# A change to a kernel

A Trainium2 kernel in raw Bass. Each change is traced through the code before it is run; then its result is given, and at the end why.

## The inputs

From the reference program:

~~~python
D_MODEL = 1024
BATCH = 1
SEQ = 512
DEPTH = 2
F32 = jnp.float32
GRID_W = 64
HEAD_DIM = 64
BRANCH_WIDTH = 256
N_BRANCHES = 4
LN_EPS = 1e-5
RMS_EPS = 1e-6
HY_WIDTH = 256
HY_ORDER = 2
HY_POS_EMB = 33
HY_FILT_HID = 64
HY_TARGET = 1e-2
HY_SHORT_DECAY_PCT = 0.3
HY_LONG_DECAY_PCT = 1.5
DIL_GROUPS = ((128, 1), (512, 4), (2048, 16))
DIL_N_GROUPS = 3
DIL_HEADS_PER_GROUP = 4
DIL_N_HEADS = DIL_N_GROUPS * DIL_HEADS_PER_GROUP
DIL_WIDTH = DIL_N_HEADS * HEAD_DIM
DIL_BLOCK = 128
S5_WIDTH = 256
S5_GROUP = 16
S5_N_GROUPS = S5_WIDTH // S5_GROUP
S5_STATE = 64
S5_DT_MIN = 1e-3
S5_DT_MAX = 1e-1
GQA_HEADS = 4
GQA_KV_HEADS = 2
GQA_WIDTH = GQA_HEADS * HEAD_DIM
GQA_KV_WIDTH = GQA_KV_HEADS * HEAD_DIM
GQA_BLOCK = 128
ROPE_THETA = 10000.0
IN_SPLITS = (3 * HY_WIDTH, 3 * DIL_WIDTH, S5_WIDTH, GQA_WIDTH, GQA_KV_WIDTH, GQA_KV_WIDTH, N_BRANCHES * D_MODEL)
N_IN = sum(IN_SPLITS)
N_EXPERTS = 16
EC_CAPACITY = 2
EXPERT_FF = 1024
DN_ALPHA = (2 * DEPTH) ** 0.25
~~~

## The kernel

This version passes the check below. Parts that the changes do not touch are left out, as marked.

~~~python
import math
from contextlib import ExitStack
import numpy as np
import concourse.bass as bass
from concourse import mybir
F32 = mybir.dt.float32
F32R = mybir.dt.float32r
ALU = mybir.AluOpType
ACT = mybir.ActivationFunctionType
AX = mybir.AxisListType
P = 128
SEQ, DM, DEPTH = 512, 1024, 2
NT = SEQ // P
ND = DM // P
HD = 64
HYW, S5W = 256, 256
DILH, GROUPS, SLOTS = 12, 3, 4
# ... lines 18 to 20 left out
CW = 256
# ... lines 22 to 27 left out
FIRST_CHUNKS = [S50, GQ0, GK0, HY0, HY0 + 1, HY0 + 2]
SECOND_CHUNKS = list(range(DQ0, S50))
BRANCHES = [0, 2, 1, 3]
GATE_CHUNKS = [GATE0 + 4 * b + q for b in BRANCHES for q in range(4)]
RING = 4
SLOTS_E = 8
WB = 2
SPLIT_CHUNKS = SECOND_CHUNKS + GATE_CHUNKS
OUT_CHUNKS = DM // CW
N_FIRST, N_SECOND, N_GATE = len(FIRST_CHUNKS), len(SECOND_CHUNKS), len(GATE_CHUNKS)
PER_LAYER = N_FIRST + N_SECOND + N_GATE + OUT_CHUNKS
# ... lines 39 to 84 left out
        self.eng, self.sem, self.n = eng, sem, 0
# ... lines 86 to 108 left out
for _step, _i in FIRST_STEPS:
    UNIT_NAMES += {
        "mlp": [("mlp", _i)],
        "filter": [("filter", _i, 0), ("filter", _i, 1)],
        "norm": [("norm",)],
        "spectrum": [("spectrum", _i, 0), ("spectrum", _i, 1)],
        "nyquist": [("nyquist",)],
        "tokens": [("tokens", _i)],
        "forward": [("forward", _i, f) for f in range(NT)],
        "back": [("back", _i, c) for c in range(2)],
# ... lines 119 to 121 left out
SECOND_STEPS = [("split", 0), ("split", 1)] + [("halves", _c) for _c in range(ND)] + [("table", 8), ("rms", 0)]
# ... lines 123 to 132 left out
SECOND_STEPS += [("project", 8), ("output", 15), ("values", 8), ("split", 2 * N_SECOND), ("split", 2 * N_SECOND + 1), ("gelu", 0), ("glu", 0), ("glu", 1)]
HEADS = [g * SLOTS + s for s in range(SLOTS) for g in range(GROUPS)]
UNITS = []
for _n in range(DILH + GQH):
    UNITS += [(_n, None)] if _n < DILH and HEADS[_n] >= SLOTS else [(_n, _b) for _b in range(NT)]
N_UNITS = len(UNITS)
UNITS_BY = [sum(1 for _u in UNITS if _u[0] <= _n) for _n in range(DILH + GQH)]
N_DIL = UNITS_BY[DILH - 1]
GATE_UNITS = [_w for _w in range(2, N_DIL - 2) if _w % 3 != 0] + list(range(N_DIL + 1, N_UNITS, 2))
ATTEND_STEPS = []
for _w in range(N_UNITS + 2):
    if _w < N_UNITS:
        ATTEND_STEPS.append(("scores", _w))
    if _w < 2:
        ATTEND_STEPS += [("move", 2 * _w), ("move", 2 * _w + 1)]
    if _w in GATE_UNITS:
        _g = GATE_UNITS.index(_w)
        ATTEND_STEPS += [("gate", _g), ("split", _g + 2)]
    if 1 <= _w <= N_UNITS:
        ATTEND_STEPS.append(("turn", _w - 1))
    if _w >= 2:
        ATTEND_STEPS.append(("mix", _w - 2))
        _n = UNITS[_w - 2][0]
        if _n < DILH and _n % GROUPS == GROUPS - 1:
            ATTEND_STEPS.append(("combine", _n // GROUPS))
    if _w == N_DIL + 4:
        ATTEND_STEPS += [("features", (1, 0)), ("features", (1, 1))]
_gates = len(GATE_UNITS)
for _i in range(_gates, 2 * N_GATE):
# ... lines 162 to 167 stand in the diff
    g = {k: np.asarray(v) for k, v in inputs.items()}
    L = DEPTH
    d = {k: g[k] for k in ("ln_in_g", "ln_in_b", "w_in", "hy_w1", "hy_w2", "hy_w3", "w_branch", "w_out",
                           "ln1_g", "ln1_b", "router_w", "exp_w_gate", "exp_w_up", "exp_w_down", "ln2_g", "ln2_b")}
    d["x"] = g["x"][0]
    cols = lambda a: a.reshape(L, -1, P).transpose(0, 2, 1)
    d["hy_cols"] = np.stack([g["hy_freq"][:, 0], g["hy_freq"][:, 1], g["hy_b1"], g["hy_b2"]], -1)
    d["hy_conv"] = np.stack([cols(g["hy_conv_w"][:, 0]), cols(g["hy_conv_w"][:, 1]), cols(g["hy_conv_w"][:, 2]),
                             cols(g["hy_conv_b"])], -1)
    d["hy_bias_row"] = g["hy_bias"].reshape(L, 512)
    d["s5_dcol"] = cols(g["s5_d"])
    d["s5_glu_bcol"] = cols(g["s5_glu_b"])
    d["s5_glu_w"] = g["s5_glu_w"]
    tiles = lambda a: a.reshape(L, 2, 2, 4, P).transpose(0, 4, 2, 1, 3).reshape(L, P, S5_TILES)
    dt = np.repeat(g["s5_log_dt"][..., None], HD, axis=-1)
    d["s5_par"] = np.stack([tiles(g["s5_lam_re"]), tiles(g["s5_lam_im"]), tiles(dt)], 2).transpose(0, 1, 2, 3)
    bt = np.zeros((L, S5_TILES, P, 2, P), np.float32)
    ct = np.zeros((L, P, 2, S5_TILES, 32), np.float32)
    for part, (b, c) in enumerate(((g["s5_b_re"], g["s5_c_re"]), (g["s5_b_im"], g["s5_c_im"]))):
        for n in range(S5_TILES):
            jc, dr, jj = n // 8, n % 8 // 4, n % 4
# ... lines 189 to 195 left out
def build(nc, A, out, stage=99, depth=DEPTH):
    ctx = ExitStack()
    sems = []
    def sem(name):
        s = ctx.enter_context(nc.semaphore(name))
        sems.append(s)
        return s
    K = 1024
    class Area:
        def __init__(self, base, end):
            self.base, self.end = base, end
        def take(self, name, shape, dtype=F32):
            n = (4 * int(np.prod(shape[1:])) + 31) // 32 * 32
            a = nc.alloc_sbuf_tensor_at(name, shape, dtype, offset=FLOOR + self.base)
            self.base += n
            assert self.base <= self.end, (name, self.base, self.end)
            return a
    FLOOR = (nc.sbuf_base + 31) // 32 * 32
    END = 207 * K
    assert FLOOR + END <= nc.sbuf_usable_end
    m = Area(0, END)
    hT = m.take("hT", [P, ND, SEQ])
    ring = m.take("ring", [P, RING, ND, CW])
    ident = m.take("ident", [P, P])
    y_at = m.base
# ... lines 221 to 233 left out
    base = m.base
# ... lines 235 to 247 left out
    s5_end = m.base
# ... lines 249 to 254 left out
    z0_at = m.base
    z0 = m.take("z0", [P, NT, HYW])
    x1 = m.take("x1", [P, NT, HYW])
    share = m.base
    m = Area(z0_at, share)
# ... lines 260 to 262 left out
    m = Area(share, END)
# ... lines 264 to 274 left out
    m = Area(share, END)
# ... lines 276 to 278 left out
    prod = nc.alloc_sbuf_tensor_at("prod", [P, 4, NT, HYW], F32, offset=FLOOR + share)
    assert m.base <= END
    m = Area(s5_end, END - 8 * K)
# ... lines 282 to 285 left out
    kg = m.take("kg", [P, SEQ])
    attend_at = m.base
    gnorm = m.take("gnorm", [P, 6 * HD])
    rcos = m.take("rcos", [P, NT, HD])
    rsin = m.take("rsin", [P, NT, HD])
    gluw = m.take("gluw", [P, 2, S5W])
    glub = m.take("glub", [P, 2])
    ra_at = m.base
    ra = m.take("ra", [P, NT, 6 * HD])
    rb = m.take("rb", [P, NT, 6 * HD])
    vt = m.take("vt", [P, 2, SEQ])
    m = Area(ra_at, END - 8 * K)
    zg = m.take("zg", [P, 2, SEQ])
    zs = m.take("zs", [P, 2, SEQ])
    m = Area(0, 16 * K)
    h_lower = m.take("h_lower", [P, ND, SEQ], F32R)
    h_upper0 = Area(END - 8 * K, END).take("h_upper0", [P, ND // 2, SEQ], F32R)
    h_upper1 = Area(y_at + 8 * K, y_at + 16 * K).take("h_upper1", [P, ND // 2, SEQ], F32R)
    m = Area(16 * K, 48 * K)
    graw = m.take("graw", [P, 2, ND, CW])
    gsplit = m.take("gsplit", [P, 2, 2, ND, P], F32R)
# ... lines 307 to 313 stand in the diff
    m = Area(attend_at, END - 8 * K)
    pT = m.take("pT", [P, 2, SEQ])
    wb = m.take("wb", [P, WB, 2, CW])
    th = m.take("th", [P, 2, SEQ])
    term = m.take("term", [P, SEQ])
    yt = m.take("yt", [P, NT, 256])
    obuf = m.take("obuf", [P, 3, 4, HD])
    low = m.take("low", [P, 64])
    ssum = m.take("ssum", [P, 64])
# ... lines 323 to 328 stand in the diff
    accx = m.take("accx", [P, NT, DM])
    ering = [m.take(f"ering{i}", [P, 4, DM]) for i in range(6)]
    ering.append(nc.alloc_sbuf_tensor_at("ering6", [P, 4, DM], F32, offset=FLOOR))
    ering.append(nc.alloc_sbuf_tensor_at("ering7", [P, 4, DM], F32, offset=FLOOR + y_at))
    lng = m.take("lng", [P, DM])
    lnb = m.take("lnb", [P, DM])
    lnst = m.take("lnst", [P, NT, 12])
    lnmv = m.take("lnmv", [P, NT, 2])
    lnrs = m.take("lnrs", [P, NT])
    lnsh = m.take("lnsh", [P, NT])
    rmax = m.take("rmax", [P, NT])
    rw = m.take("rw", [P, ND, NE])
    m = Area(y_at, y_at + 16 * K)
    affT = m.take("affT", [NE, SEQ])
    work = m.take("work", [NE, SEQ])
    gt = m.take("gt", [NE, SEQ])
    eq = m.take("eq", [NE, SEQ])
    top8 = m.take("top8", [NE, 8])
    left = m.take("left", [NE, 1])
    m = Area(16 * K, 48 * K)
    xs = m.take("xs", [P, ND, P])
# ... lines 350 to 357 left out
    acc = ctx.enter_context(nc.psum_tensor("acc", [P, 2, 512], F32))
    pair = ctx.enter_context(nc.psum_tensor("pair", [P, 2, 512], F32))
# ... lines 360 to 362 left out
    acc_full, acc_free = sem("acc_full"), sem("acc_free")
# ... lines 364 to 381 left out
    glu_in = sem("glu_in")
    rms_sum = sem("rms_sum")
    rms_root = sem("rms_root")
    rope_done = sem("rope_done")
    heads_full = sem("heads_full")
    heads_free = sem("heads_free")
    glu_z = sem("glu_z")
    glu_full = sem("glu_full")
    glu_gate = sem("glu_gate")
    glu_out = sem("glu_out")
    low_done = sem("low_done")
    exp_done = sem("exp_done")
    turn_full = sem("turn_full")
    turn_out = sem("turn_out")
    mix_full = sem("mix_full")
    score_full = sem("score_full")
    comb_arg = sem("comb_arg")
    comb_exp = sem("comb_exp")
    gate_out = sem("gate_out")
    side_full = sem("side_full")
    side_free = sem("side_free")
# ... lines 403 to 408 stand in the diff
             self.stored) = self.all = [sem(name + n) for n in ("_loaded", "_var", "_root", "_scale", "_normed",
                                                                "_product", "_out", "_full", "_free", "_stored")]
    norm_1, norm_2 = Norm("norm_1"), Norm("norm_2")
    dve_link5 = sem("dve_link5")
    x_in = sem("x_in")
    consts = sem("consts")
    rw_in = sem("rw_in")
    route_full = sem("route_full")
    route_arg = sem("route_arg")
    route_exp = sem("route_exp")
    route_soft = sem("route_soft")
    route_turned = sem("route_turned")
    aff_out = sem("aff_out")
    pos_ready = sem("pos_ready")
    pos_turned = sem("pos_turned")
    pos_out = sem("pos_out")
    slots_in = sem("slots_in")
    gather_full = sem("gather_full")
    xs_out = sem("xs_out")
    pgT_full = sem("pgT_full")
    pgT_out = sem("pgT_out")
    spread_full = sem("spread_full")
    spread_free = sem("spread_free")
    hid_out = sem("hid_out")
    silu_out = sem("silu_out")
    oute_out = sem("oute_out")
    hidT_full = sem("hidT_full")
    hidT_out = sem("hidT_out")
    chosen = sem("chosen")
    b_in = [sem(f"b_in{i}") for i in range(2)]
    far_in = [sem(f"far_in{i}") for i in range(2)]
# ... lines 440 to 449 stand in the diff
                                                    spread_free, hid_out, silu_out, oute_out, hidT_full, hidT_out, chosen]
    C = A["const"]
    def chunk_arrived(eng, n):
        eng.wait_ge(ring_in[n % RING], 16 * (n // RING + 1))
    def b_load(sp, l, n):
        if n >= 2:
            sp.wait_ge(bu_full, n - 1)
        sp.dma_start(bT[:, n % 2], A["s5_b"][l, n]).then_inc(b_in[n % 2], 16)
    def ring_loads(sp, l, first, count):
        for n in range(first, first + count):
            if n >= RING:
                sp.wait_ge(acc_full, 2 * (n - RING + 1))
            src = A["w_in"][l].rearrange("(c p) n -> p c n", p=P)[:, :, FIRST_CHUNKS[n] * CW:(FIRST_CHUNKS[n] + 1) * CW]
            sp.dma_start(ring[:, n % RING], src).then_inc(ring_in[n % RING], 16)
    def raw_load(sp, l, m):
        if m < 2:
            last = max(n for n in range(N_FIRST) if n % RING == m)
            sp.wait_ge(acc_full, 2 * last + 2)
        else:
            sp.wait_ge(split_low, 2 * (m - 2) + 2)
        c = SPLIT_CHUNKS[m]
        src = A["w_in"][l].rearrange("(c p) n -> p c n", p=P)[:, :, c * CW:(c + 1) * CW]
        sp.dma_start(graw[:, m % 2], src).then_inc(graw_in[m % 2], 16)
    def raw_half(g):
        return graw[:, g // 2 % 2, :, g % 2 * P:(g % 2 + 1) * P]
    def split_upper(act, g):
        act.wait_ge(graw_in[g // 2 % 2], 16 * (g // 4 + 1))
        if g >= 2:
            act.wait_ge(acc_full, 2 * N_FIRST + g - 1)
        act.activation(gsplit[:, g % 2, 0], raw_half(g), ACT.Copy).then_inc(split_up, 1)
    def split_lower(eng, g):
        eng.wait_ge(split_up, g + 1)
        eng.tensor_tensor(gsplit[:, g % 2, 1], raw_half(g), gsplit[:, g % 2, 0], ALU.subtract).then_inc(split_low, 1)
    def three_passes(pe, out_, a, b, first, last):
        pe.matmul(out_, a[0], b[0], start=first, stop=False)
        pe.matmul(out_, a[0], b[1], start=False, stop=False)
        return pe.matmul(out_, a[1], b[0], start=False, stop=last)
    def split_features(pe, g, uppers):
        for c in range(ND):
            if g == 0:
                pe.wait_ge(halves_low, c + 1)
            w = [gsplit[:, g % 2, part, c, :] for part in range(2)]
# ... lines 492 to 504 stand in the diff
                           start=(c == 0), stop=(c == ND - 1))
        return mm
    def project_tokens(pe, n, j):
        for q in range(2):
            t = 2 * j + q
            for c in range(ND):
                mm = pe.matmul(acc[:, j, q * CW:(q + 1) * CW], hT[:, c, t * P:(t + 1) * P],
                               ring[:, n % RING, c, :], start=(c == 0), stop=(c == ND - 1))
        return mm
    def project(pe, n, by_tokens):
        chunk_arrived(pe, n)
        for j in range(2):
            if n >= 1:
                pe.wait_ge(acc_free, 2 * (n - 1) + j + 1)
            mm = (project_tokens if by_tokens else project_features)(pe, n, j)
            mm.then_inc(acc_full, 1)
    def apart(a):
        return a.rearrange("p (m t) -> p t m", t=NT)
    def s5_inputs(pe, n):
        jc, d = n // 8, n % 8 // 4
# ... lines 525 to 540 left out
    def s5_turns(act, n):
        if n >= 1:
            act.wait_ge(tabled, n)
        act.activation(turn[:, :], iota[:, :], ACT.Copy, scale=par[:, 7, n:n + 1]).then_inc(turned, 1)
# ... lines 545 to 551 left out
    def s5_fractions(dve, n, link):
# ... lines 553 to 555 left out
        link(dve.tensor_scalar(frac[:, :], turn[:, :], ROUND, ROUND, ALU.add, ALU.subtract))
        dve.tensor_tensor(frac[:, :], turn[:, :], frac[:, :], ALU.subtract).then_inc(fracted, 1)
    def s5_scan(dve, n, link):
# ... lines 559 to 566 left out
        link(dve.tensor_tensor(rot[:, 0, 1], rot[:, 0, 1], rot[:, 1, 0], ALU.subtract))
# ... lines 568 to 576 left out
        dve.tensor_tensor(xx[:, 0], rot[:, 0, 0], rot[:, 1, 1], ALU.subtract)
# ... lines 578 to 598 left out
    def first_programs(l, block):
# ... lines 600 to 635 left out
        def _(act):
# ... lines 637 to 645 left out
            for step, i in FIRST_STEPS:
                if step == "project":
                    for j in range(2):
                        act.wait_ge(acc_full, 2 * i + j + 1)
                        if i == 0:
                            ins = act.activation(uT[:, j, :], acc[:, j, :], ACT.Copy)
                        elif i <= 2:
                            ins = act.activation(gtok[:, 2 * j:2 * j + 2, (i - 1) * CW:i * CW],
                                                 acc[:, j, :].rearrange("p (q n) -> p q n", q=2), ACT.Copy)
                        else:
# ... lines 656 to 658 left out
                            ins = act.activation(hyT[:, 2 * (i - 3) + j, 1:SEQ + 1], acc[:, j, :], ACT.Copy)
# ... lines 660 to 678 left out
                elif step == "spectrum":
                    act.wait_ge(kre_raw, i + 1)
                    link(act.activation(kre[:, i, :], kre[:, i, :], ACT.Copy, scale=wf[:, i:i + 1]))
                    if i == 3:
                        act.sem_inc(kre_ready, 1)
                elif step == "tokens":
                    bank = unit_full(act, ("tokens", i))
                    dst = (z0, x1)[i // 2][:, 2 * (i % 2):2 * (i % 2) + 2, :]
                    ins = act.activation(dst, bank.rearrange("p (q n) -> p q n", q=2), ACT.Copy)
                    unit_read(act, link, ins, ("tokens", i))
                    act.sem_inc(tokens_out, 1)
                elif step == "forward":
                    for f in range(NT):
# ... lines 692 to 694 left out
                        ins = act.activation(spec[:, f, :, :], bank.rearrange("p (q n) -> p q n", q=2), ACT.Copy)
# ... lines 696 to 698 left out
        def _(dve):
# ... lines 700 to 707 left out
            link(dve.tensor_scalar(pr(8), pr(7), ROUND, ROUND, ALU.add, ALU.subtract))
            link(dve.tensor_tensor(pr(7), pr(7), pr(8), ALU.subtract))
# ... lines 710 to 727 left out
            link(dve.tensor_tensor(pr(15), pr(15), pr(9), ALU.subtract))
# ... lines 729 to 738 left out
            link.mark(dve.tensor_tensor(cr, r4[0], r4[1], ALU.subtract))
            link(dve.scalar_tensor_tensor(ci, r4[2], -1.0, r4[3], ALU.mult, ALU.subtract))
            for step, i in FIRST_STEPS:
# ... lines 742 to 748 left out
                elif step == "mlp":
# ... lines 750 to 754 left out
                    link(dve.tensor_scalar(sq[0:HD, 1, :], sq[0:HD, 0, :], ROUND, ROUND, ALU.add, ALU.subtract))
                    dve.tensor_tensor(sq[0:HD, 1, :], sq[0:HD, 0, :], sq[0:HD, 1, :], ALU.subtract).then_inc(mlp_arg, 1)
                elif step == "filter":
# ... lines 758 to 768 left out
                    link(dve.tensor_tensor(fb[:, i, :], fa[:, i, :], bwd[:, :], ALU.subtract))
# ... lines 770 to 819 left out
                elif step == "product":
# ... lines 821 to 832 left out
                    link.mark(dve.tensor_tensor(prod[:, 0], prod[:, 0], prod[:, 1], ALU.subtract))
# ... lines 834 to 933 left out
    def second_block(l):
        with nc.Block() as block:
            @block.sync
            def _(sp):
# ... lines 938 to 942 left out
                for m in range(2, N_SECOND + 2):
# ... lines 944 to 947 left out
            def _(pool):
                for g in range(2 * N_SECOND + 2):
# ... lines 950 to 955 left out
            def _(act):
                link = Link(act, act_link2)
                for step, i in SECOND_STEPS:
                    if step == "project":
                        for j in range(2):
                            act.wait_ge(acc_full, 2 * (N_FIRST + i) + j + 1)
                            c = i
                            if c < 3:
# ... lines 964 to 966 left out
                                link.mark(act.activation(tiles(qd[0:HD, 2 * (2 * c + j), :]), apart(acc[0:HD, j, :]), ACT.Copy, scale=-(HD ** -0.5)))
                                ins = act.activation(tiles(qd[HD:P, 2 * (2 * c + j) + 1, :]), apart(acc[HD:P, j, :]), ACT.Copy, scale=-(HD ** -0.5))
                            elif c == 3:
                                ins = act.activation(kd[:, j, :], acc[:, j, :], ACT.Copy)
                            elif c < 6:
                                ins = act.activation(kd[:, 2 * (c - 3) + j, :].rearrange("p (t m) -> p t m", t=NT), apart(acc[:, j, :]), ACT.Copy)
                            else:
                                if c > 6:
                                    act.wait_ge(values_full, 2 * (c - 7) + j + 1)
                                ins = act.activation(vt[:, j, :], acc[:, j, :], ACT.Copy)
                            ins.then_inc(acc_free, 1)
                            if 2 * i + j + 2 < 2 * N_SECOND:
                                split_upper(act, 2 * i + j + 2)
                    elif step == "halves":
                        act.activation((h_upper0, h_upper1)[i // 4][:, i % 4, :], hT[:, i, :], ACT.Copy).then_inc(halves_up, 1)
# ... lines 982 to 989 left out
                    elif step == "heads":
# ... lines 991 to 993 left out
                        if i < 2:
                            link.mark(act.activation(qg[0:HD, i, :], misc[0:HD, i % 2, :], ACT.Copy, scale=-(HD ** -0.5)))
                            ins = act.activation(qg[HD:P, i + 2, :], misc[HD:P, i % 2, :], ACT.Copy, scale=-(HD ** -0.5))
                        else:
                            ins = act.activation(kg[:, :], misc[:, i % 2, :], ACT.Copy)
                        ins.then_inc(heads_free, 1)
                    elif step == "values":
                        for j in range(2):
                            act.wait_ge(values_full, 2 * (i - 6) + j + 1)
                            at = (i - 6) * CW + j * P
                            act.activation(vd[:, :, at:at + P], misc[:, j, :].rearrange("p (t n) -> p t n", t=NT), ACT.Copy).then_inc(values_out, 1)
# ... lines 1005 to 1014 left out
            def _(dve):
                link = Link(dve, dve_link2)
                for step, i in SECOND_STEPS:
# ... lines 1018 to 1024 left out
                    elif step == "halves":
                        dve.wait_ge(halves_up, i + 1)
                        dve.tensor_tensor(h_lower[:, i, :], hT[:, i, :], (h_upper0, h_upper1)[i // 4][:, i % 4, :], ALU.subtract).then_inc(halves_low, 1)
# ... lines 1028 to 1065 left out
            def _(pe):
                for step, i in SECOND_STEPS:
                    if step == "project":
                        for g in (2 * i, 2 * i + 1):
                            pe.wait_ge(split_low, g + 1)
                            pe.wait_ge(acc_free, 2 * N_FIRST + g - 1)
                            split_features(pe, g, (h_upper0, h_upper1)).then_inc(acc_full, 1)
# ... lines 1073 to 1084 left out
                    elif step == "values":
                        pe.wait_ge(acc_free, 2 * (N_FIRST + i) + 2)
# ... lines 1087 to 1103 left out
    def attend_block(l):
        with nc.Block() as block:
            @block.sync
            def _(sp):
                def gate_loads(n):
                    if n >= 2:
                        raw_load(sp, l, N_SECOND + n)
                    if n >= WB:
                        sp.wait_ge(side_full, SIDE[("gate", 2 * (n - WB) + 1)] + 1)
                    br, c = BRANCHES[n // 4], n % 4
                    src = A["w_branch"][l, br].rearrange("(k p) n -> p k n", p=P)[:, :, c * CW:(c + 1) * CW]
                    sp.dma_start(wb[:, n % WB], src).then_inc(wb_in[n % WB], 16)
                def far_load(n):
                    if n >= 2:
                        sp.wait_ge(low_done, UNITS_BY[n - 2])
                    sp.dma_start(far[:, n % 2, :], C["c_far"][HEADS[n]]).then_inc(far_in[n % 2], 16)
                far_load(0)
                for n in range(WB):
                    gate_loads(n)
                far_load(1)
                for step, i in ATTEND_STEPS:
                    if step == "scores":
                        n = UNITS[i][0]
                        if i + 1 == UNITS_BY[n] and n + 2 < DILH:
# ... lines 1128 to 1135 stand in the diff
                    if step == "scores":
                        act.wait_ge(low_done, i + 1)
                        if i >= 2:
                            act.wait_ge(turn_full, i - 1)
                        n, b = UNITS[i]
                        src = sm if n < DILH else pair
                        if b is None:
                            for t in range(NT):
                                keys = slice(t * P, (t + 1) * P)
                                ins = act.activation(pr[:, i % 2, keys], src[:, i % 2, keys], ACT.Exp, scale=-1.0,
                                                     bias=low[:, 4 * n + t:4 * n + t + 1], accum_out=ssum[:, 4 * n + t:4 * n + t + 1])
                        else:
                            at = slice(4 * n + b, 4 * n + b + 1)
# ... lines 1149 to 1154 stand in the diff
                        split_upper(act, 2 * N_SECOND + i)
                    elif step == "turn":
                        act.wait_ge(turn_full, i + 1)
                        if i >= 2:
                            act.wait_ge(mix_full, i - 1)
                        act.activation(pT[:, i % 2, :], ys[:, i % 2, :], ACT.Copy).then_inc(turn_out, 1)
                    elif step == "combine":
                        act.wait_ge(comb_arg, i + 1)
                        act.activation(ew[:, :], ew[:, :], ACT.Exp).then_inc(comb_exp, 1)
                    elif step == "gate":
                        n, j = N_FIRST + N_SECOND + i // 2, i % 2
                        act.wait_ge(acc_full, 2 * n + j + 1)
                        if i >= 2:
                            act.wait_ge(gate_out, i - 1)
                        act.activation(th[:, j, :], acc[:, j, :], ACT.Tanh, scale=0.5).then_inc(acc_free, 1)
            @block.vector
            def _(dve):
                link = Link(dve, dve_link3)
                for step, i in ATTEND_STEPS:
                    if step == "scores":
                        n, b = UNITS[i]
                        dve.wait_ge(score_full, i + 1)
                        if n < DILH:
                            dve.wait_ge(far_in[n % 2], 16 * (n // 2 + 1))
                            if i >= 2:
                                dve.wait_ge(exp_done, i - 1)
                            if b is None:
                                v = sm[:, i % 2, :].rearrange("p (t m) -> p t m", t=NT)
                                link(dve.tensor_tensor(v, pair[:, i % 2, :].rearrange("p (t m) -> p t m", t=NT),
                                                       far[:, n % 2, 0:P].unsqueeze(1).to_broadcast([P, NT, P]), ALU.add))
                                dve.tensor_reduce(low[:, 4 * n:4 * n + 4], v, AX.X, ALU.min).then_inc(low_done, 1)
                            else:
                                dve.tensor_tensor_reduce(out=sm[:, i % 2, :], in0=pair[:, i % 2, :],
                                                         in1=far[:, n % 2, NT - 1 - b:NT - 1 - b + SEQ], scale=1.0, scalar=3e38,
# ... lines 1189 to 1194 stand in the diff
                        n = UNITS[i][0]
                        dve.wait_ge(mix_full, i + 1)
                        own = HD * (HEADS[n] % 2 if n < DILH else (n - DILH) // 2)
                        bank = misc[:, 0, :].rearrange("p (b d) -> p b d", d=P)[:, :, own:own + HD]
                        if n < DILH:
                            link(dve.tensor_copy(obuf[:, n % 3], bank))
                        else:
                            h = n - DILH
                            dve.wait_ge(exp_done, i + 1)
                            link(dve.reciprocal(rs[:, :], ssum[:, 4 * n:4 * n + 4]))
                            link(dve.tensor_tensor(yt[:, :, h * HD:(h + 1) * HD], bank, rs[:, :].unsqueeze(2).to_broadcast([P, 4, HD]), ALU.mult))
                        dve.sem_inc(o_free, 1)
                    elif step == "combine":
                        lo = low[:, 12 * i:12 * i + 12]
                        dve.wait_ge(exp_done, UNITS_BY[GROUPS * i + GROUPS - 1])
                        link(dve.tensor_tensor(rs[:, :], lo[:, 0:4], lo[:, 4:8], ALU.min))
                        link(dve.tensor_tensor(rs[:, :], rs[:, :], lo[:, 8:12], ALU.min))
                        v3 = lambda a: a.rearrange("p (g b) -> p g b", g=3)
                        link(dve.tensor_tensor(v3(ew[:, :]), rs[:, :].unsqueeze(1).to_broadcast([P, 3, 4]), v3(lo), ALU.subtract))
                        dve.sem_inc(comb_arg, 1)
# ... lines 1215 to 1234 left out
                    elif step == "gate":
                        br, d = i // 8, i % 8
                        dve.wait_ge(acc_free, 2 * (N_FIRST + N_SECOND) + i + 1)
                        dve.wait_ge(side_full, SIDE[("gate", i)] + 1)
                        if br == 0:
                            link(dve.scalar_tensor_tensor(merged[:, d, :], th[:, i % 2, :], 1.0, misc[:, 1, :], ALU.add, ALU.mult))
                            dve.sem_inc(side_free, 1)
                        else:
                            link(dve.scalar_tensor_tensor(term[:, :], th[:, i % 2, :], 1.0, misc[:, 1, :], ALU.add, ALU.mult))
                            dve.sem_inc(side_free, 1)
                            link(dve.tensor_tensor(merged[:, d, :], merged[:, d, :], term[:, :], ALU.add))
                        if br == 3:
                            link(dve.tensor_scalar(merged[:, d, :], merged[:, d, :], 0.5, None, ALU.mult))
                        dve.sem_inc(gate_out, 1)
            @block.tensor
            def _(pe):
                for step, i in ATTEND_STEPS:
# ... lines 1252 to 1275 left out
                    elif step == "mix":
# ... lines 1277 to 1290 left out
                        mm.then_inc(mix_full, 1)
# ... lines 1292 to 1300 left out
                    elif step == "gate":
                        n, j = N_FIRST + N_SECOND + i // 2, i % 2
                        g = 2 * N_SECOND + i
                        pe.wait_ge(split_low, g + 1)
                        if i == 0:
                            pe.wait_ge(moved, 4)
                        pe.wait_ge(acc_free, 2 * N_FIRST + g - 1)
                        split_features(pe, g, (h_upper0, h_upper1_moved)).then_inc(acc_full, 1)
                        br = BRANCHES[i // 8]
                        if j == 0:
                            pe.wait_ge(wb_in[i // 2 % WB], 16 * (i // 2 // WB + 1))
                        if SIDE[("gate", i)] >= 1:
                            pe.wait_ge(side_free, SIDE[("gate", i)])
                        for k in range(2):
                            mm = pe.matmul(misc[:, 1, :], wb[:, i // 2 % WB, k, j * P:(j + 1) * P], yT[br][:, k, :], start=(k == 0), stop=(k == 1))
# ... lines 1316 to 1346 left out
    def norm_scalar(act, z, x, lag):
        for stage_, t in norm_order([("root", 0), ("apply", 0), ("copy", lag)]):
# ... lines 1349 to 1354 left out
            else:
                for s in range(2):
                    act.wait_ge(z.full, 2 * t + s + 1)
                    act.activation(hT[:, 4 * s:4 * s + 4, t * P:(t + 1) * P], misc[:, s, :].rearrange("p (c n) -> p c n", c=4),
                                   ACT.Copy).then_inc(z.free, 1)
# ... lines 1360 to 1381 left out
    def expert_load(sp, l, i, u):
        w, q, half = USES[u]
        k, n = slot(i, u)
        if n >= 2:
            sp.wait_ge(slot_used[k], n - 1)
        src = A[w][l, 2 * i + q].rearrange("(c p) n -> p c n", p=P)[:, 4 * half:4 * half + 4, :]
        sp.dma_start(ering[k][:, :, :], src).then_inc(slot_in[k], 16)
    def start_block():
        z = norm_1
        with nc.Block() as block:
            @block.sync
            def _(sp):
                for t in range(NT):
                    sp.dma_start(h[:, t, :], A["x"][t * P:(t + 1) * P, :]).then_inc(rows_in[t], 16)
# ... lines 1396 to 1402 left out
                pool.memset(half_pi[:, :], math.pi / 2)
                pool.memset(eps_ln[:, :], LN_EPS).then_inc(consts, 1)
                pool.memset(eps_rms[:, :], RMS_EPS)
                norm_pool(pool, z)
            @block.scalar
            def _(act):
                act.wait_ge(consts, 1)
                norm_scalar(act, z, h, 1)
            @block.vector
            def _(dve):
                norm_vector(dve, Link(dve, dve_link4), z, h, 1, lambda t, s: dve.wait_ge(rows_in[t], 16))
            @block.tensor
            def _(pe):
                pe.wait_ge(x_in, 32)
                for t in range(NT):
                    turn_tile(pe, z, t)
    def finish_block(l):
        z = norm_1
        with nc.Block() as block:
            @block.sync
            def _(sp):
# ... lines 1424 to 1430 stand in the diff
            @block.gpsimd
            def _(pool):
                norm_pool(pool, z)
            @block.scalar
            def _(act):
                norm_scalar(act, z, h, 1)
                act.wait_ge(route_arg, 1)
                act.activation(aff[:, :, :], aff[:, :, :], ACT.Exp).then_inc(route_exp, 1)
                act.wait_ge(route_turned, 1)
                act.activation(affT[:, :], pair[0:NE, 1, :], ACT.Copy).then_inc(aff_out, 1)
                for t in range(NT):
                    act.activation(accx[:, t, :], h[:, t, :], ACT.Copy, scale=ALPHA)
                act.wait_ge(pos_turned, 1)
                act.activation(posT[:, :, :], pair[:, 0, 0:NT * NE].rearrange("p (t e) -> p t e", e=NE), ACT.Copy).then_inc(pos_out, 1)
            @block.vector
            def _(dve):
                link = Link(dve, dve_link4)
                def residual(t, s):
                    u = 2 * (N_FIRST + N_SECOND + N_GATE) + 2 * t + s
                    if t == 0 and s == 0:
                        dve.wait_ge(x_in, 16)
                    dve.wait_ge(acc_full, u + 1)
                    hs = h[:, t, s * 512:(s + 1) * 512]
                    link(dve.scalar_tensor_tensor(hs, hs, ALPHA, acc[:, s, :], ALU.mult, ALU.add))
# ... lines 1455 to 1459 left out
                link(dve.tensor_tensor(aff[:, :, :], lg, rmax[:, :].unsqueeze(2).to_broadcast([P, NT, NE]), ALU.subtract))
                dve.sem_inc(route_arg, 1)
                dve.wait_ge(route_exp, 1)
                link(dve.tensor_reduce(rmax[:, :], aff[:, :, :], AX.X, ALU.add))
                link(dve.reciprocal(rmax[:, :], rmax[:, :]))
                link(dve.tensor_tensor(aff[:, :, :], aff[:, :, :], rmax[:, :].unsqueeze(2).to_broadcast([P, NT, NE]), ALU.mult))
                dve.sem_inc(route_soft, 1)
                dve.wait_ge(aff_out, 1)
                for r in range(CAP // 8):
                    src = affT if r == 0 else work
                    link(dve.max(top8[:, :], src[:, :]))
                    if r < CAP // 8 - 1:
                        link(dve.match_replace(work[:, :], top8[:, :], src[:, :], -1.0))
                kth = top8[:, 7:8]
                every = wide(ones[0:NE, 0:1], SEQ)
                link.mark(dve.tensor_scalar(gt[:, :], affT[:, :], kth, None, ALU.is_gt))
                link(dve.tensor_scalar(eq[:, :], affT[:, :], kth, None, ALU.is_equal))
                link.mark(dve.tensor_reduce(left[:, :], gt[:, :], AX.X, ALU.add))
                link(dve.tensor_tensor_scan(work[:, :], every, eq[:, :], 0.0, ALU.mult, ALU.add))
                link(dve.tensor_scalar(left[:, :], left[:, :], -1.0, float(CAP), ALU.mult, ALU.add))
                link(dve.scalar_tensor_tensor(eq[:, :], work[:, :], left[:, 0:1], eq[:, :], ALU.is_le, ALU.mult))
                link(dve.tensor_tensor(gt[:, :], gt[:, :], eq[:, :], ALU.add))
                link(dve.tensor_tensor_scan(work[:, :], every, gt[:, :], 0.0, ALU.mult, ALU.add))
# ... lines 1483 to 1498 stand in the diff
                    for k in range(ND):
                        mm = pe.matmul(pair[:, 0, t * NE:(t + 1) * NE], hT[:, k, t * P:(t + 1) * P], rw[:, k, :], start=(k == 0), stop=(k == ND - 1))
                    return mm
                out_tile(0)
                out_tile(1)
                turn_tile(pe, z, 0)
                out_tile(2)
                pe.wait_ge(rw_in, 16)
                route_tile(0)
                turn_tile(pe, z, 1)
                out_tile(3)
                route_tile(1)
                turn_tile(pe, z, 2)
                route_tile(2)
                turn_tile(pe, z, 3)
                mm = route_tile(3)
                mm.then_inc(route_full, 1)
                pe.wait_ge(route_soft, 1)
                for t in range(NT):
                    mm = pe.transpose(pair[0:NE, 1, t * P:(t + 1) * P], aff[:, t, :], ident[:, :])
# ... lines 1519 to 1523 left out
    def experts_block(l):
        z = norm_2
        PAIRS = NE // 2
        with nc.Block() as block:
            @block.sync
            def _(sp):
                norm_loads(sp, z, A["ln2_g"][l], A["ln2_b"][l])
                sp.dma_start(slots[:, :], C["c_iota"][:, 1:CAP + 1]).then_inc(slots_in, 16)
                for i in range(PAIRS):
                    for u in range(7 if i == 0 else 0, len(USES)):
                        expert_load(sp, l, i, u)
# ... lines 1535 to 1542 left out
            def _(act):
                for i in range(PAIRS):
                    act.wait_ge(gather_full, i + 1)
                    act.activation(xs[:, :, :], misc[:, :, :].rearrange("p b (c n) -> p (b c) n", n=P), ACT.Copy).then_inc(xs_out, 1)
# ... lines 1547 to 1549 left out
                    act.activation(pgT[:, i % 2, :], misc[:, 0, :], ACT.Copy).then_inc(pgT_out, 1)
                    for q in range(2):
# ... lines 1552 to 1555 left out
                        act.activation(sg[:, :], acc[:, 0, :], ACT.Silu).then_inc(silu_out, 1)
# ... lines 1557 to 1559 left out
                        act.activation(hidT[:, q, :], misc[:, q, :], ACT.Copy).then_inc(hidT_out, 1)
# ... lines 1561 to 1563 left out
                    act.activation(oute[:, :], ys[:, :, :].rearrange("p a n -> p (a n)"), ACT.Copy).then_inc(oute_out, 1)
                norm_scalar(act, z, accx, 2)
            @block.vector
            def _(dve):
# ... lines 1568 to 1588 left out
                for i in range(PAIRS):
                    if i + 1 < PAIRS:
                        choose(i + 1)
                    for q in range(2):
# ... lines 1593 to 1596 left out
                        dve.tensor_tensor(hid[:, :], sg[:, :], acc[:, 1, :], ALU.mult).then_inc(hid_out, 1)
# ... lines 1598 to 1606 left out
            def _(pe):
                def gather(i):
# ... lines 1609 to 1611 left out
                    for c in range(ND):
# ... lines 1613 to 1620 left out
                def hidden(i, q):
# ... lines 1622 to 1624 left out
                    for part in range(2):
                        for half in range(2):
# ... lines 1627 to 1629 left out
                            for c in range(4):
                                for n in range(2):
                                    mm = pe.matmul(acc[CAP * n:CAP * n + CAP, part, :], xs[:, 4 * half + c, q * CAP:(q + 1) * CAP],
# ... lines 1633 to 1693 left out
    clear_block(norm_1.all + [consts, x_in, dve_link4] + rows_in)
# ... lines 1695 to 1721 left out
~~~

## The check

Each version is built for the chip and then run in the instruction-level simulator with its race detector on. The run must end, and the outputs must be finite and agree with the reference within bounds. A version can fail by a data race, a semaphore race, a deadlock, NaN or inf, wrong values, a read of memory that it has not written, or a refusal by the build. The simulator fills memory that was never written with NaN and refuses most reads of bytes that still belong to an earlier tile.

## Change 1, to the kernel above

~~~diff
--- before.py
+++ after.py
@@ -162,6 +162,10 @@
     if _i == 24:
         ATTEND_STEPS += [("features", (3, 0)), ("features", (3, 1))]
     ATTEND_STEPS += [("gate", _i)] + ([("split", _i + 2)] if _i + 2 < 2 * N_GATE else [])
+    if 26 <= _i < 26 + OUT_CHUNKS:
+        ATTEND_STEPS += [("w_out", _i - 26)]
+    if _i >= 2 * N_GATE - 2:
+        ATTEND_STEPS += [("merged", 4 * (_i % 2) + _d) for _d in range(4)]
 SIDE = {s: n for n, s in enumerate(x for x in ATTEND_STEPS if x[0] in ("gate", "features"))}
 assert len(SIDE) == 36
 def lay_out(inputs):
@@ -307,7 +311,9 @@
     m = Area(base + 8 * K, base + 16 * K)
     h_upper1_moved = m.take("h_upper1_moved", [P, ND // 2, SEQ], F32R)
     m = Area(base + 16 * K, s5_end)
+    merged_at = m.base
     merged = m.take("merged", [P, ND, SEQ])
+    far_at = m.base
     far = m.take("far", [P, 2, FARW])
     sm = m.take("sm", [P, 2, SEQ])
     pr = m.take("pr", [P, 2, SEQ])
@@ -323,6 +329,13 @@
     ew = m.take("ew", [P, 12])
     es = m.take("es", [P, 12])
     rs = m.take("rs", [P, 4])
+    m = Area(s5_end, attend_at)
+    wo_raw = m.take("wo_raw", [P, OUT_CHUNKS, ND, CW])
+    wo_lower = nc.alloc_sbuf_tensor_at("wo_lower", [P, OUT_CHUNKS, ND, CW], F32R, offset=FLOOR + s5_end)
+    wo_upper = [m.take(f"wo_upper{c}", [P, ND, CW], F32R) for c in range(OUT_CHUNKS - 1)]
+    wo_upper.append(Area(far_at, far_at + 8 * K).take("wo_upper_last", [P, ND, CW], F32R))
+    merged_lower = nc.alloc_sbuf_tensor_at("merged_lower", [P, ND, SEQ], F32R, offset=FLOOR + merged_at)
+    merged_upper = Area(16 * K, 32 * K).take("merged_upper", [P, ND, SEQ], F32R)
     m = Area(base, END)
     h = m.take("h", [P, NT, DM])
     assert m.base == base + 16 * K
@@ -403,6 +416,7 @@
     yt_ready = sem("yt_ready")
     o_free = sem("o_free")
     rows_in = [sem(f"rows_in{t}") for t in range(NT)]
+    wo_in = rows_in
     class Norm:
         def __init__(self, name):
             (self.loaded, self.var, self.root, self.scale, self.normed, self.product, self.out, self.full, self.free,
@@ -440,10 +454,10 @@
     wb_in = [sem(f"wb_in{i}") for i in range(WB)]
     graw_in = [sem(f"graw_in{i}") for i in range(2)]
     moved = sem("moved")
+    out_up, out_low, merged_up, merged_low = (sem(n) for n in ("out_up", "out_low", "merged_up", "merged_low"))
     values_full, values_out = sem("values_full"), sem("values_out")
     halves_up, halves_low = sem("halves_up"), sem("halves_low")
     split_up, split_low = sem("split_up"), sem("split_low")
-    wo_in = [sem(f"wo_in{i}") for i in range(OUT_CHUNKS)]
     slot_in = [sem(f"slot_in{i}") for i in range(SLOTS_E)]
     slot_used = [sem(f"slot_used{i}") for i in range(SLOTS_E)]
     late_sems = norm_2.all + slot_in + slot_used + [dve_link5, slots_in, gather_full, xs_out, pgT_full, pgT_out, spread_full,
@@ -492,13 +506,9 @@
             mm = three_passes(pe, acc[:, g % 2, :], w, (uppers[c // 4][:, c % 4, :], h_lower[:, c, :]), c == 0, c == ND - 1)
         return mm
     def out_load(sp, l, c):
-        if c < 2:
-            slot_last = max(m for m in range(len(SPLIT_CHUNKS)) if m % 2 == c)
-            sp.wait_ge(split_low, 2 * slot_last + 2)
-        else:
-            sp.wait_ge(acc_full, 2 * (N_FIRST + N_SECOND + N_GATE) - 3 + c)
+        sp.wait_ge(mix_full, N_UNITS)
         src = A["w_out"][l].rearrange("(c p) n -> p c n", p=P)[:, :, c * CW:(c + 1) * CW]
-        sp.dma_start(ring[:, c], src).then_inc(wo_in[c], 16)
+        sp.dma_start(wo_raw[:, c], src).then_inc(wo_in[c], 16)
     def project_features(pe, n, j):
         for c in range(ND):
             mm = pe.matmul(acc[:, j, :], ring[:, n % RING, c, j * P:(j + 1) * P], hT[:, c, :],
@@ -1128,8 +1138,9 @@
                             far_load(n + 2)
                     elif step == "gate" and i % 2 and i // 2 + WB < N_GATE:
                         gate_loads(i // 2 + WB)
-                for c in range(OUT_CHUNKS):
-                    out_load(sp, l, c)
+                    elif step == "gate" and i == 2 * (N_GATE - WB):
+                        for c in range(OUT_CHUNKS):
+                            out_load(sp, l, c)
             @block.scalar
             def _(act):
                 for step, i in ATTEND_STEPS:
@@ -1149,6 +1160,16 @@
                             ins = act.activation(pr[:, i % 2, :], src[:, i % 2, :], ACT.Exp, scale=-1.0, bias=low[:, at],
                                                  accum_out=ssum[:, at])
                         ins.then_inc(exp_done, 1)
+                    elif step == "w_out":
+                        act.wait_ge(wo_in[i], 16)
+                        if i == 0:
+                            act.wait_ge(mix_full, N_UNITS)
+                        act.activation(wo_upper[i][:, :, :], wo_raw[:, i], ACT.Copy).then_inc(out_up, 1)
+                    elif step == "merged":
+                        if i == 0:
+                            act.wait_ge(split_low, 2 * len(SPLIT_CHUNKS))
+                        act.wait_ge(gate_out, 2 * N_GATE - ND + i + 1)
+                        act.activation(merged_upper[:, i, :], merged[:, i, :], ACT.Copy).then_inc(merged_up, 1)
                     elif step == "move":
                         act.activation(h_upper1_moved[:, i, :], h_upper1[:, i, :], ACT.Copy).then_inc(moved, 1)
                     elif step == "split":
@@ -1189,6 +1210,12 @@
                                                          op0=ALU.add, op1=ALU.min, accum_out=low[:, 4 * n + b:4 * n + b + 1]).then_inc(low_done, 1)
                         else:
                             dve.tensor_reduce(low[:, 4 * n + b:4 * n + b + 1], pair[:, i % 2, :], AX.X, ALU.min).then_inc(low_done, 1)
+                    elif step == "w_out":
+                        dve.wait_ge(out_up, i + 1)
+                        dve.tensor_tensor(wo_lower[:, i], wo_raw[:, i], wo_upper[i][:, :, :], ALU.subtract).then_inc(out_low, 1)
+                    elif step == "merged":
+                        dve.wait_ge(merged_up, i + 1)
+                        dve.tensor_tensor(merged_lower[:, i, :], merged[:, i, :], merged_upper[:, i, :], ALU.subtract).then_inc(merged_low, 1)
                     elif step == "split":
                         split_lower(dve, 2 * N_SECOND + i)
                     elif step == "mix" and i + 1 == UNITS_BY[UNITS[i][0]]:
@@ -1424,7 +1451,9 @@
                 sp.dma_start(h[:, :, :], out.rearrange("(t p) n -> p t n", p=P)).then_inc(x_in, 16)
                 norm_loads(sp, z, A["ln1_g"][l], A["ln1_b"][l])
                 sp.dma_start(rw[:, :, :], A["router_w"][l].rearrange("(c p) e -> p c e", p=P)).then_inc(rw_in, 16)
-                for u in range(6):
+                expert_load(sp, l, 0, 5)
+                sp.wait_ge(acc_full, 2 * (N_FIRST + N_SECOND + N_GATE + OUT_CHUNKS))
+                for u in range(5):
                     expert_load(sp, l, 0, u)
                 sp.wait_ge(route_full, 1)
                 expert_load(sp, l, 0, 6)
@@ -1483,16 +1512,17 @@
                 dve.tensor_tensor(work[:, :], work[:, :], gt[:, :], ALU.mult).then_inc(pos_ready, 1)
             @block.tensor
             def _(pe):
+                pe.wait_ge(out_low, OUT_CHUNKS)
+                pe.wait_ge(merged_low, ND)
                 def out_tile(t):
                     for s in range(2):
                         pe.wait_ge(acc_free, 2 * (N_FIRST + N_SECOND + N_GATE) + 2 * t + s - 1)
                         for q in range(2):
                             c = 2 * s + q
-                            if t == 0:
-                                pe.wait_ge(wo_in[c], 16)
                             for k in range(ND):
-                                mm = pe.matmul(acc[:, s, q * CW:(q + 1) * CW], merged[:, k, t * P:(t + 1) * P],
-                                               ring[:, c, k, :], start=(k == 0), stop=(k == ND - 1))
+                                x = (merged_upper[:, k, t * P:(t + 1) * P], merged_lower[:, k, t * P:(t + 1) * P])
+                                w = (wo_upper[c][:, k, :], wo_lower[:, c, k, :])
+                                mm = three_passes(pe, acc[:, s, q * CW:(q + 1) * CW], x, w, k == 0, k == ND - 1)
                         mm.then_inc(acc_full, 1)
                 def route_tile(t):
                     pe.wait_ge(z.free, 2 * t + 2)
~~~

### Trace

1. The diff, hunk by hunk.
- Step list: adds ("w_out", 0..3) after tail gates 26..29, and ("merged", d) after gates 30 and 31.
- Layout: names `merged_at` and `far_at`. Adds `wo_raw`, `wo_lower` (F32R, over `wo_raw`), `wo_upper` 0..2 after it, `wo_upper_last` over `far`, `merged_lower` over `merged`, and `merged_upper` at 16K..32K.
- Semaphores: `wo_in` becomes `rows_in`; adds `out_up, out_low, merged_up, merged_low`.
- `out_load`: waits for `mix_full` and targets `wo_raw`. SP issues it at gate 28.
- ACT and DVE: new branches "w_out" and "merged".
- Finish block: SP loads expert use 5, waits for `acc_full`, then loads 0..4. PE waits for `out_low` and `merged_low` and runs `three_passes`.

2. Step counts. Dilated heads below 4 give four units and the others one, so 4*(4+1+1)=24, and four GQA heads give 16. `N_UNITS`=40 and `N_DIL`=24. `GATE_UNITS` has 2,4,5,7,8,10,11,13,14,16,17,19,20 (13) and 25..39 odd (8), so 21 gates. The tail runs 21..31. Thus 26..29 give w_out 0..3, gate 30 gives merged 0..3 and gate 31 gives merged 4..7. All come after mix 39. `SIDE` counts only gate and features: 32+4=36, as asserted.

3. Space. `wo_raw` is 4*8*256*4 = 32K and three uppers are 24K, so 56K in [s5_end, attend_at). That range holds four left-out allocations and `kg`. The index use gives qd 12*2K=24K, kd 6*2K=12K, vd 4*768*4=12K, qg 4*2K=8K, kg 2K: 58K if those are the four. In bytes, 57344 against 59392. The declarations themselves are left out, but their uses demand these sizes. `merged_upper` is 16K in its 16K, and `wo_upper_last` is 8K in its 8K.

4. Does the SP order deadlock with ACT's w_out 0? ACT does gate 26, split 28, then waits for `wo_in[0]`. SP must first pass `gate_loads(15)` at gate 27, which waits for `split_low` 2*22+2=46 and `side_full` of gate 27. PE gate 27 (g=45) needs `split_low` 46, supplied by split 27 at step 25. It needs `acc_free` 12+44=56, which is 12+18+26, reached by ACT gate 25. It needs `side_free` from DVE gate 26, which needs ACT gate 26. All of these stand before w_out 0 on their queues, so PE gate 27 runs, SP passes, and `out_load` finds `mix_full` 40. ACT split 28 (g=46) needs chunk 23, loaded by `gate_loads(14)` behind `split_low` 44. No cycle.

5. Who still reads the bytes under `wo_raw` when the DMA lands? The readers of qd, kd, vd, qg and kg are PE scores and mixes. The wait `sp.wait_ge(mix_full, N_UNITS)` covers mix 39, and the Trainium skill (TensorE: Matmul & The Clock Gate) states that matmuls complete in program order, so all of them are done. The left-out "features" lines are not visible; their operands, the branch outputs such as `yt`, have storage outside this range in the printed layout.

6. The uppers. ACT writes `wo_upper[0..2]` after `wait_ge(mix_full, N_UNITS)`. `wo_upper_last` covers `far` and most or all of `sm`. The last `far` read is DVE's dilated scores, which signal `low_done`. ACT waited for that, and also for `mix_full` 40. The `far` DMAs were waited for by DVE before those reads, so the new write is ordered after them too. Any `pr` bytes touched were read by PE turns, before mix 39.

7. `wo_lower` in place. DVE waits for `out_up` i+1, which ACT raises on completion of its own read of `wo_raw[:, i]`, after `wo_in[i]` 16. DVE then reads and overwrites the same elements at the same addresses. DMA to ACT to DVE is a chain, so DVE needs no wait on `wo_in`. The copy and subtract into F32R repeat the `h_lower` over `hT` form.

8. `merged`. For d, ACT waits for `gate_out` 32-8+d+1 = 25+d: 25 for d=0 (gate 24 done), 32 for d=7 (gate 31 done). The increment follows `link(...)` of the final multiply by 0.5. At merged 0..3 the values are 25..28, while DVE has gates 24..27 behind no later ACT step. Merged 4..7 come after ACT's gate 31, so no cycle. DVE waits for `merged_up` d+1 before overwriting row d. Gate 31 writes only d=7, later split in its turn.

9. `merged_upper` at 16K..32K lies on `graw`; `gsplit` begins at 32K. The last `graw` reader is `split_lower` g=49. ACT waits for `split_low` 2*25=50, and g=0..49 makes exactly 50. Split 31 is issued at step 29, before merged 0. Gates 30 and 31 on PE read `gsplit`, which is untouched.

10. Semaphore alias. `rows_in` is raised in the start block and then named in the printed `clear_block`. In the attend block each gets one load per layer and a wait for 16. The per-layer clear is in left-out lines; nothing printed excludes these or the four new semaphores from it. The number of semaphores stays the same, four removed and four added.

11. Finish, PE. Out tiles use lhsT x of [128,128] and rhs w of [128,256], passes upper-upper, upper-lower, lower-upper, with start on the first of k=0. The second q clears bits of the whole bank, but the q=0 group is already closed and only its data is needed, which the Trainium skill (PSUM) says is kept. All operands are F32R and written: `out_low` 4 and `merged_low` 8 equal the increments.

12. Finish, overwrites. `h` is 16K at base, `accx` lies on `merged`, and `ering0..5` start at base+32K, +48K, ..., +112K. `ering0..4` cover the w_out tensors. SP waits for `acc_full` 2*(6+9+16+4)=70, and 62+8 out increments reach 70 with tile 3. Does early `ering5` hit `wo_upper2`? Passing takes give attend_at+5.5K+16K (plus a few bytes) ≤ 199K, so attend_at ≤ 177.5K. With 58K in the range, the uppers end 2K below that, ≤ 175.5K. base is at least 48.5K+16K = 64.5K, since `h_upper1` reaches y_at+16K below it, so `ering5` starts at or above 176.5K. It clears by at least 1K. `slot(0,5)` itself is left out; use 5 is taken as slot 5.

13. The other finish writes: `lng` and later tiles start at base+128K, beyond the uppers. `hT` is 0..16K. `xs` and its neighbours from 16K up follow routing, as they did when `ring` was read there. `accx` is written after `route_turned`, behind every out matmul. `rw`, `lng` and `lnb` loads are issued before SP's new wait, so norm and routing do not depend on it.

14. Weighing. Every new wait has a matching count, and every overlay is ordered behind its last reader. The riskiest access is the `ering5` load issued before the `acc_full` wait, closed by the address bound of step 12. Next is the w_out overlay, closed by `sp.wait_ge(mix_full, N_UNITS)`. Remaining doubt lies in the left-out sizes and the clear list. The forecast is a pass.

Verdict before the run: it passes the check (chance of passing: 82 in 100).

### Result

The version passed the check.

## Why change 1 passed

A near version failed with a data race:

~~~text
RaceCondition: Single-core race (core 0)
WRITE(wo_raw_142) without proper synchronization with prior op WRITE(wo_raw_142) that updates rows_in0 to 16, but this WRITE only waited on rows_in0 >= 0 since its last clear or decrement (16 increments before that are not counted). Both are SDMA packets (numbered per (queue, engine) ring, over the whole run, in the order their producers registered them): prior is packets on HWDGE queue of SP (qSPDynamicHW) engines 0,1,2,3,4,5,6,7,8,9,10,11,12,13,14,15 (#107 on engine 0); current is packets on HWDGE queue of SP (qSPDynamicHW) engines 0,1,2,3,4,5,6,7,8,9,10,11,12,13,14,15 (#111 on engine 0): sa [cut]
[cut]
~~~

From that version to this one:

~~~diff
--- before.py
+++ after.py
@@ -1139,5 +1139,5 @@
                     elif step == "gate" and i % 2 and i // 2 + WB < N_GATE:
                         gate_loads(i // 2 + WB)
-                    elif step == "gate" and i // 2 + WB == N_GATE:
+                    elif step == "gate" and i == 2 * (N_GATE - WB):
                         for c in range(OUT_CHUNKS):
                             out_load(sp, l, c)
@@ -1167,4 +1167,6 @@
                         act.activation(wo_upper[i][:, :, :], wo_raw[:, i], ACT.Copy).then_inc(out_up, 1)
                     elif step == "merged":
+                        if i == 0:
+                            act.wait_ge(split_low, 2 * len(SPLIT_CHUNKS))
                         act.wait_ge(gate_out, 2 * N_GATE - ND + i + 1)
                         act.activation(merged_upper[:, i, :], merged[:, i, :], ACT.Copy).then_inc(merged_up, 1)
~~~

The easiest place to break is the number of times SP issues the loads. `wo_raw` is not a ring: it has one slot and one write per chunk, and each `wo_in[c]` is waited for only at 16. `elif step == "gate" and i == 2 * (N_GATE - WB):` is true only for i = 28.

The near version tested `i // 2 + WB == N_GATE`. That holds when i // 2 is 14, so for i = 28 and 29, and all four loads went out twice. The second round passed the same `sp.wait_ge(mix_full, N_UNITS)` and waited for nothing that the first had raised. The message says this: two SP DMA writes of `wo_raw`, the later having waited only on rows_in0 >= 0. The Trainium skill (DMA: Bandwidth & Descriptors) states the rule: two DMAs on one queue are not ordered, and only the completion semaphore orders them.

The near version also lacked `act.wait_ge(split_low, 2 * len(SPLIT_CHUNKS))`. `merged_upper` lies on `graw`. ACT's gate 30 implies only `split_low` 49, so `split_lower` g = 49 could still be reading slot 0, whose first bytes `merged_upper[:, 0, :]` overwrites. `gate_out` 25 does not cover that read. The wait for 50 does. That race was not run, since the run stopped at the first one.

The trace in hindsight. The forecast was right. Step 9 closes one of the two points on which the near version differs: 50 splits against a wait for 50, with `graw` below `gsplit`. The other, the single issue of the loads, is only asserted, in step 1 ("SP issues it at gate 28") and step 10 ("one load per layer"); it holds, since only i = 28 satisfies the test. Steps 3 and 12 rest on left-out sizes and on `slot`, and steps 5 and 10 on left-out "features" lines and the clear list. The pass settles those doubts for the simulator's schedule and race detector, not for the chip.

To carry over. When DMA loads are moved into a step loop, enumerate every index for which the guard is true: a test on `i // 2` fires twice. When a new tensor overlays a staging buffer, count the wait up to the last reader, here 50 and not the 49 that the neighbouring matmul implies.
